# A change to a kernel

A Trainium2 kernel in Tile for eight cores. Each change is traced through the code before it is run; then its result is given, and at the end why.

## The inputs

From the reference program:

~~~python
D_MODEL = 1024
BATCH = 1
SEQ = 1024
DEPTH = 1
RMS_EPS = 1e-6
SSD_D_INNER = 2 * D_MODEL
SSD_HEADDIM = 64
SSD_N_HEADS = SSD_D_INNER // SSD_HEADDIM
SSD_N_GROUPS = 4
SSD_D_STATE = 128
SSD_CONV = 4
SSD_CHUNK = 128
SSD_CONV_DIM = SSD_D_INNER + 2 * SSD_N_GROUPS * SSD_D_STATE
MLSTM_N_HEADS = 4
MLSTM_D_V = 2 * D_MODEL
MLSTM_D_QK = D_MODEL
MLSTM_HEAD_V = MLSTM_D_V // MLSTM_N_HEADS
MLSTM_HEAD_QK = MLSTM_D_QK // MLSTM_N_HEADS
MLSTM_CONV = 4
MLSTM_CHUNK = 128
D_FF = -(-(8 * D_MODEL) // (3 * 256)) * 256
IN_SPLITS = (SSD_D_INNER,
             SSD_CONV_DIM,
             SSD_N_HEADS,
             2 * MLSTM_D_QK,
             MLSTM_D_V,
             MLSTM_D_V,
             2 * MLSTM_N_HEADS,
             2 * D_MODEL)
D_IN_PROJ = sum(IN_SPLITS)
kernel_name = "hybrid_ssd_mlstm_gated_adaln_block"
_first_inputs = setup_float32
_narrow_inputs = setup_float32
~~~

## The kernel

This version passes the check below. Parts that the changes do not touch are left out, as marked.

~~~python
import math
from contextlib import ExitStack
import concourse.bass as bass
import concourse.tile as tile
from concourse import mybir
from concourse.kernels.custom_comms import mesh
from concourse.replica_groups import get_cc_xor_peer_info
BF = mybir.dt.bfloat16
F32 = mybir.dt.float32
ALU = mybir.AluOpType
AF = mybir.ActivationFunctionType
ALL = [list(range(8))]
EPS = 1e-6
N1, N2, N3, N4 = 6, 40, 40, 26
ARENA = 184 * 1024
dt_bytes = {BF: 2, F32: 4}
LN16 = math.log(16.0)
C_Z, C_XS, C_B, C_C, C_DT = 0, 2048, 4096, 4608, 5120
C_Q, C_K, C_V, C_O, C_IF, C_G = 5152, 6176, 7200, 9248, 11296, 11304
def input_shard_spec():
    return {}
def kernel(tc, ins, outs):
    nc = tc.nc
    V, S, P, T = nc.vector, nc.scalar, nc.gpsimd, nc.tensor
    ds = bass.ds
    es = ExitStack()
    E = mybir.EngineType
    ENG = {E.PE, E.Activation, E.DVE, E.Pool}
    def route(arm, rank):
        info = get_cc_xor_peer_info(arm.logical, (arm.logical % 8) ^ rank, node_id_4=arm.node_id_4)
        return dict(pid=info.peer_pid, routing_id=info.peer_routing_id, dma_engine_mask=info.peer_dma_mask)
    def engines_between(arm, src, dst):
        base = arm.logical - arm.logical % 8
        info = get_cc_xor_peer_info(base + src, src ^ dst, node_id_4=arm.node_id_4)
        return bin(info.peer_dma_mask).count("1")
# ... lines 36 to 39 left out
    const = es.enter_context(tc.sbuf_pool(name="const", bufs=1))
# ... lines 41 to 46 left out
    held = {}
    def place(size, top=False):
        spans = sorted(held.values())
        edges = [(0, 0)] + spans + [(ARENA, ARENA)]
        holes = [(a[1], b[0]) for a, b in zip(edges, edges[1:]) if b[0] - a[1] >= size]
        if not holes:
            return None
        return holes[-1][1] - size if top else holes[0][0]
    def at(name, shape, dt, top=False):
        n = dt_bytes[dt]
        for d in shape[1:]:
            n *= d
        n = -(-n // 32) * 32
        off = held.pop("=" + name)[0] if "=" + name in held else place(n, top)
        assert off is not None, (name, n, sorted((v, k) for k, v in held.items()))
        held[name] = (off, off + n)
        return arena.tile(list(shape), dt, name=name, offset=off)
    def reserve(*sizes):
        for name, n in sizes:
            n = -(-n // 32) * 32
            off = place(n)
            held["=" + name] = (off, off + n)
    def rel(*names):
        for name in names:
            del held[name]
    def mm(shape=(128, 512), dt=F32, name="mm"):
        return pp.tile(list(shape), dt, name="mm", tag="mm")
    def sm(shape=(128, 512), dt=F32):
        return psm.tile(list(shape), dt, name="sm", tag="sm")
    def trp(shape=(128, 8, 128), dt=BF):
        return ptr.tile(list(shape), dt, name="tr", tag="tr")
    w_in = ins["w_in"][0].rearrange("(k p) c -> p k c", p=128)
    w_ada = ins["w_ada"][0].rearrange("(k p) c -> p k c", p=128)
    crow8 = const.tile([8, 128], BF, name="crow8")
    nc.sync.dma_start(out=crow8[:], in_=ins["c"][0].rearrange("(k p) -> k p", p=128))
    wada1 = at("wada1", [128, 8, 256], BF)
    nc.sync.dma_start(out=wada1[:], in_=w_ada[:, :, ds(pid * 256, 256)])
    bada = at("bada", [1, 768], BF)
    nc.sync.dma_start(out=bada[:, 0:256], in_=ins["b_ada"][:, ds(pid * 256, 256)])
    x_sb = at("x_sb", [128, 8, 1024], BF)
    xv = ins["x"][0].rearrange("(c p) d -> p c d", p=128)
    for c in range(0, 8, 2):
        nc.sync.dma_start(out=x_sb[:, c:c + 2, :], in_=xv[:, c:c + 2, :])
    for name, n in (("sqa", 2048), ("sqv", 2048), ("dgx", 2048), ("mrow1", 1024), ("mall1", 1024)):
        reserve((name, n))
    reserve(("hT0", 8192), ("gma0", 4096), ("vext0", 2056), ("vw0", 2056), ("hT1", 8192), ("wzo", 8192), ("wg", 4096),
            ("gma1", 4096), ("vext1", 2056), ("vw1", 2056), ("dtm", 2048), ("pair", 12288), ("xsT", 4096),
            ("raw6", 192), ("sp5", 160), ("l5", 160), ("cum", 320), ("dec", 128), ("expA", 128), ("expT", 128),
            ("fnrow", 2048), ("nrow", 256), ("mall2", 2048), ("gb", 1024), ("bg", 32), ("u", 32), ("mc", 32), ("mend", 36),
            ("wst", 32), ("spc", 32), ("emt", 32), ("lft", 32), ("z8", 32), ("ab", 160))
    identf = const.tile([128, 128], F32, name="identf")
    P.memset(identf[:], 0.0)
    P.affine_select(out=identf[:], in_=identf[:], pattern=[[-1, 128]], compare_op=ALU.not_equal, fill=1.0, base=0, channel_multiplier=1)
    ident = const.tile([128, 128], BF, name="ident")
    V.tensor_copy(ident[:], identf[:])
    nhalf = const.tile([128, 8], F32, name="nhalf")
    P.memset(nhalf[:], -0.5)
    onesf = const.tile([128, 128], F32, name="onesf")
    P.memset(onesf[:], 1.0)
    ones = const.tile([128, 128], BF, name="ones")
    P.memset(ones[:], 1.0)
    triuf = const.tile([128, 128], F32, name="triuf")
    P.affine_select(out=triuf[:], in_=onesf[:], pattern=[[1, 128]], compare_op=ALU.is_ge, fill=0.0, base=0, channel_multiplier=-1)
    triu = const.tile([128, 128], BF, name="triu")
    V.tensor_copy(triu[:], triuf[:])
    strict = const.tile([128, 128], BF, name="strict")
    P.affine_select(out=strict[:], in_=onesf[:], pattern=[[-1, 128]], compare_op=ALU.is_ge, fill=0.0, base=-1, channel_multiplier=1)
    nl16 = const.tile([128, 1], F32, name="nl16")
    P.memset(nl16[:], -LN16)
    cps = trp((128, 8))
    T.transpose(cps[:], crow8[:], ident[0:8, 0:8])
    cact = const.tile([128, 8], BF, name="cact")
    S.activation(cact[:], cps[:], AF.Silu)
    m1 = sm((1, 256))
    for k in range(8):
        T.matmul(m1[:], lhsT=cact[:, k:k + 1], rhs=wada1[:, k, :], start=k == 0, stop=k == 7)
    mrow1 = at("mrow1", [1, 256], F32)
    V.tensor_add(mrow1[:], m1[:], bada[:, 0:256])
    mall1 = at("mall1", [8, 256], F32)
    mesh.tile_mesh_allgather_device(tc, mall1[:], mrow1[:], "R p f -> S (R p) f", replica_groups=ALL)
    gate = const.tile([1, 4], F32, name="gate")
    nc.sync.dma_start(out=gate[0:1, 0:1], in_=mrow1[0:1, 0:1])
    def load_w(name, segs, n):
        t = at(name, [128, 8, n], BF)
        o = 0
        for off, w in segs:
            nc.sync.dma_start(out=t[:, :, o:o + w], in_=w_in[:, :, ds(off, w)])
            o += w
        return t
    hd = pid // 2
    par = pid % 2
    wv6 = load_w("wv6", [(C_V + pid * 256, 256), (C_DT + pid * 4, 4), (C_IF + 4 + hd, 1), (C_IF + hd, 1)], 262)
    prow = const.tile([1, 16], BF, name="prow")
    nc.sync.dma_start(out=prow[:, 0:4], in_=ins["ssd_dt_bias"][:, ds(pid * 4, 4)])
    nc.sync.dma_start(out=prow[:, 4:5], in_=ins["mlstm_if_bias"][:, ds(4 + hd, 1)])
    nc.sync.dma_start(out=prow[:, 5:6], in_=ins["mlstm_if_bias"][:, ds(hd, 1)])
    nc.sync.dma_start(out=prow[:, 6:10], in_=ins["ssd_a_log"][:, ds(pid * 4, 4)])
    drow = const.tile([1, 4], BF, name="drow")
    nc.sync.dma_start(out=drow[:], in_=ins["ssd_d"][:, ds(pid * 4, 4)])
    wbc = load_w("wbc", [(C_B + par * 512 + hd * 128, 128)], 128)
    cw = at("cw", [5, 5, 128], BF)
# ... lines 148 to 159 left out
    fnrow = at("fnrow", [1, 1024], BF)
    nc.sync.dma_start(out=fnrow[:], in_=ins["final_norm_w"][:].unsqueeze(0))
    nrow = at("nrow", [32, 128], BF)
# ... lines 163 to 166 left out
    ssx = const.tile([128, 8], F32, name="ssx")
    rsx = const.tile([128, 8], F32, name="rsx")
# ... lines 169 to 171 left out
    def stats(c, on_dve):
        if on_dve:
            V.scalar_tensor_tensor(sqv[:], x_sb[:, c, :], 1.0, x_sb[:, c, :], op0=ALU.mult, op1=ALU.mult, accum_out=ssx[:, c:c + 1])
        else:
            S.activation(sqa[:], x_sb[:, c, :], AF.Square, accum_out=ssx[:, c:c + 1])
    def rstd_x(hf):
        hs = slice(4 * hf, 4 * hf + 4)
        V.tensor_scalar(rsx[:, hs], ssx[:, hs], 1.0 / 1024, EPS, op0=ALU.mult, op1=ALU.add)
        P.tensor_tensor(rsx[:, hs], rsx[:, hs], nhalf[:, 0:4], op=ALU.pow)
    def diag_x(hf):
        for c in range(4 * hf, 4 * hf + 4):
            V.tensor_scalar(dgx[:, c, :], ident[:], rsx[:, c:c + 1], None, op0=ALU.mult)
    hT = [at("hT%d" % hf, [128, 8, 512], BF) for hf in range(2)]
    def x_t(hf, k):
        tp = mm((128, 4, 128)) if k % 2 else trp((128, 4, 128), F32)
        for j in range(4):
            T.matmul(tp[:, j, :], lhsT=x_sb[:, 4 * hf + j, k * 128:(k + 1) * 128], rhs=dgx[:, 4 * hf + j, :], start=True, stop=True)
        return tp[:].rearrange("p c t -> p (c t)")
    def x_evac(hf, k, tpf, on_dve):
        dst = hT[hf][:, k, :]
        if on_dve:
            V.tensor_scalar(dst, tpf, sc1[:, k:k + 1], sh1[:, k:k + 1], op0=ALU.mult, op1=ALU.add)
        else:
            S.activation(dst, tpf, AF.Identity, scale=sc1[:, k:k + 1], bias=sh1[:, k:k + 1])
# ... lines 196 to 202 left out
    sh1 = const.tile([128, 8], F32, name="sh1")
    V.tensor_copy(sh1[:].rearrange("p (r j) -> p j r", j=2), mps[:, :, 0:4])
    sc1 = const.tile([128, 8], F32, name="sc1")
# ... lines 206 to 220 left out
    par = const.tile([128, 16], F32, name="par")
# ... lines 222 to 224 left out
    dcol = const.tile([128, 4], F32, name="dcol")
# ... lines 226 to 240 left out
    wtiles = []
    done = [0]
    def pump(cap):
        while len(wtiles) < len(plan) and len(wtiles) - done[0] < cap:
            i = len(wtiles)
            src, a, b = plan[i]
            if place(a * b * 2, True) is None:
                return
            t = at("w%d" % i, [128, a, b], BF, True)
            nc.sync.dma_start(out=t[:], in_=src)
            wtiles.append(t)
    def used(n=1, cap=N4):
        for _ in range(n):
            rel("w%d" % done[0])
            done[0] += 1
        pump(cap)
# ... lines 257 to 262 left out
        ps = mm()
# ... lines 264 to 275 left out
    cwc = const.tile([128, 5, 6], F32, name="cwc")
# ... lines 277 to 280 left out
    nwc = const.tile([128, 32], F32, name="nwc")
    diagd = const.tile([128, 2, 128], BF, name="diagd")
    def conv_params():
        cwp = trp((128, 5, 6))
        for b in range(5):
            T.transpose(cwp[:, b, 0:5], cw[:, b, :], ident[0:5, 0:5])
        V.tensor_copy(cwc[:, :, 0:5], cwp[:, :, 0:5])
        for (_, _, ci, _) in blocks:
            P.affine_select(out=dgc[:, ci], in_=cwc[:, ci, 0:4].unsqueeze(2).broadcast_to([128, 4, 128]),
                            pattern=[[0, 4], [1, 128]], compare_op=ALU.is_equal, fill=0.0, base=0, channel_multiplier=-1)
        P.affine_select(out=diagd[:].rearrange("p b (j e) -> p (b j) e", e=64), in_=dcol[:].unsqueeze(2).broadcast_to([128, 4, 64]),
                        pattern=[[0, 2], [64, 2], [1, 64]], compare_op=ALU.is_equal, fill=0.0, base=0, channel_multiplier=-1)
    def proj_block(i, halves=(0, 1)):
        wt, bi, ci, dst = blocks[i]
        pre = pres[i]
        for hf in halves:
            ps = mm()
            for k in range(8):
                T.matmul(ps[:], lhsT=wt[:, k, bi * 128:(bi + 1) * 128], rhs=hT[hf][:, k, :], start=k == 0, stop=k == 7)
            V.tensor_copy(pre[:, 4 + hf * 512:4 + (hf + 1) * 512], ps[:])
    def conv_dve(i):
        wt, bi, ci, dst = blocks[i]
        pre = pres[i]
        acc = at("acc%d" % i, [128, 1024], BF)
        tmp = at("tmp%d" % i, [128, 1024], BF)
        V.tensor_scalar(acc[:], pre[:, 4:1028], cwc[:, ci, 3:4], cwc[:, ci, 4:5], op0=ALU.mult, op1=ALU.add)
        V.tensor_scalar(tmp[:], pre[:, 2:1026], cwc[:, ci, 1:2], None, op0=ALU.mult)
        V.tensor_add(acc[:], acc[:], tmp[:])
        V.scalar_tensor_tensor(acc[:], pre[:, 3:1027], cwc[:, ci, 2:3], acc[:], op0=ALU.mult, op1=ALU.add)
        V.scalar_tensor_tensor(acc[:], pre[:, 1:1025], cwc[:, ci, 0:1], acc[:], op0=ALU.mult, op1=ALU.add)
        return lambda: S.activation(dst, acc[:], AF.Silu)
    def conv_block(i):
        wt, bi, ci, dst = blocks[i]
        pre = pres[i]
        for hf in range(2):
            ps = trp((128, 512), F32)
            for s in range(4):
                T.matmul(ps[:], lhsT=dgc[:, ci, s, :], rhs=pre[:, 1 + s + hf * 512:513 + s + hf * 512], start=s == 0, stop=s == 3)
            S.activation(dst[:, hf * 512:(hf + 1) * 512], ps[:], AF.Silu, bias=cwc[:, ci, 4:5])
    A = TOT = None
    coef = const.tile([128, 5], F32, name="coef")
# ... lines 322 to 326 left out
    A, TOT = cum[:, 0], cum[:, 1]
# ... lines 328 to 346 left out
    def gs1():
        S.activation(coef[:, 0:4], par[:, 6:10], AF.Exp)
        V.tensor_scalar(coef[:, 0:4], coef[:, 0:4], -1.0, None, op0=ALU.mult)
        t5 = raw6[:, :, 0:5]
        V.tensor_scalar(raw6[:, :, 4:5], raw6[:, :, 4:5], -1.0, None, op0=ALU.mult)
        V.scalar_tensor_tensor(ab[:], t5, -1.0, t5, op0=ALU.mult, op1=ALU.max)
        S.activation(ab[:], ab[:], AF.Exp, scale=-1.0)
        S.activation(ab[:], ab[:], AF.Ln, bias=1.0)
        V.scalar_tensor_tensor(sp5[:], t5, 0.0, ab[:], op0=ALU.max, op1=ALU.add)
        V.tensor_tensor(l5[:], sp5[:], coef[:].unsqueeze(1).broadcast_to([128, 8, 5]), op=ALU.mult)
# ... lines 357 to 372 left out
    def gs_dr():
        for c in range(8):
            P.affine_select(out=gma[c // 4][:, c % 4], in_=l5[:, c, 0:4].unsqueeze(2).broadcast_to([128, 4, 128]),
                            pattern=[[0, 4], [1, 128]], compare_op=ALU.is_ge, fill=0.0, base=0, channel_multiplier=-1)
    def gs_dm(cs):
        for c in cs:
            gmf = gma[c // 4][:, c % 4].rearrange("p h l -> p (h l)")
            dm = sm()
            T.matmul(dm[:], lhsT=strict[:], rhs=gmf, start=True, stop=True)
            S.activation(gmf, dm[:], AF.Exp)
    def gs3():
        for hf in range(2):
            up = sm((1, 512))
            for j in range(4):
                T.transpose(up[:, j * 128:(j + 1) * 128], u[:, hf * 4 + j:hf * 4 + j + 1], identf[:])
            V.tensor_tensor_scan(mrow[:, hf * 512:(hf + 1) * 512], up[:], z8[0:1, 0:1].broadcast_to([1, 512]),
                                 0.0 if hf == 0 else mrow[:, 511:512], op0=ALU.max, op1=ALU.max)
    def gs4():
        for hf in range(2):
            mb = sm((128, 4, 128))
            T.matmul(mb[:].rearrange("p a b -> p (a b)"), lhsT=onesf[0:1, :], rhs=mrow[:, hf * 512:(hf + 1) * 512], start=True, stop=True)
            V.tensor_copy(mend[:, 1 + hf * 4:5 + hf * 4], mb[:, :, 127])
            dtf = at("dtf%d" % hf, [128, 4, 128], F32)
            V.tensor_tensor(dtf[:], mb[:], u[:, hf * 4:hf * 4 + 4].unsqueeze(2).broadcast_to([128, 4, 128]), op=ALU.subtract)
            P.affine_select(out=dtf[:], in_=dtf[:], pattern=[[0, 4], [1, 128]], compare_op=ALU.is_ge, fill=1e30, base=0, channel_multiplier=-1)
            for j in range(4):
                c = hf * 4 + j
                S.activation(wib[:, c, :], mb[:, j, :], AF.Exp, scale=-1.0, bias=mend[:, c:c + 1])
            S.activation(dtm[:, hf * 4:hf * 4 + 4, :], dtf[:], AF.Exp, scale=-1.0, bias=nl16[:])
        V.tensor_sub(wst[:], u[:], mend[:, 1:9])
        S.activation(wst[:], wst[:], AF.Exp, bias=nl16[:])
        V.tensor_sub(spc[:], mend[:, 0:8], mend[:, 1:9])
        S.activation(spc[:], spc[:], AF.Exp)
    def gs5():
        mcp = sm((128, 8))
        for c in range(8):
            T.transpose(mcp[:, c:c + 1], mrow[:, c * 128:(c + 1) * 128], identf[0:1, 0:1])
        V.tensor_copy(mc[:], mcp[:])
        V.tensor_add(emt[:], bg[:], mc[:])
        S.activation(emt[:], emt[:], AF.Exp, scale=-1.0)
    def gs6():
        for c in range(7):
            V.tensor_scalar(vw[c // 4][:, c % 4, :], vext[c // 4][:, c % 4, :], wst[:, c:c + 1], None, op0=ALU.mult)
    mall2 = at("mall2", [8, 512], F32)
    sh2 = const.tile([128, 8], F32, name="sh2")
    sc2 = const.tile([128, 8], F32, name="sc2")
    def mod2a():
        m2 = sm((1, 512))
        for k in range(8):
            T.matmul(m2[:], lhsT=cact[:, k:k + 1], rhs=wada2[:, k, :], start=k == 0, stop=k == 7)
        mrow2 = at("mrow2", [1, 512], F32)
        V.tensor_add(mrow2[:], m2[:], bada[:, 256:768])
        mesh.tile_mesh_allgather_device(tc, mall2[:], mrow2[:], "R p f -> S (R p) f", replica_groups=ALL)
    def mod2b():
        gbc = at("gbc", [128, 3, 1024], BF)
        mps2 = sm((128, 4, 8))
        for j in range(4):
            T.transpose(mps2[:, j, :], mall2[:, j * 128:(j + 1) * 128], identf[0:8, 0:8])
        V.tensor_copy(sh2[:].rearrange("p (r j) -> p j r", j=4), mps2[:, :, 2:4])
        V.tensor_scalar(sc2[:].rearrange("p (r j) -> p j r", j=4), mps2[:, :, 4:6], 1.0, None, op0=ALU.add)
        nps = sm((128, 32), BF)
        T.transpose(nps[:], nrow[:], ident[0:32, 0:32])
        V.tensor_copy(nwc[:, 0:16], nps[:, 0:16])
        V.tensor_scalar(nwc[:, 16:32], nps[:, 16:32], 0.5, None, op0=ALU.mult)
        gb = at("gb", [8, 512], BF)
        V.tensor_copy(gb[:], mall2[:])
        for i in range(2):
            for hf in range(2):
                ps = sm()
                r = (0, 6)[i] + hf
                T.matmul(ps[:], lhsT=ident[0:8, r:r + 1].broadcast_to([8, 128]), rhs=gb[:], start=True, stop=True)
                S.activation(gbc[:, i, hf * 512:(hf + 1) * 512], ps[:], AF.Copy, scale=(0.5, 1.0)[i])
        for hf in range(2):
            ps = sm()
            T.matmul(ps[:], lhsT=ones[0:1, :], rhs=fnrow[:, hf * 512:(hf + 1) * 512], start=True, stop=True)
            S.copy(gbc[:, 2, hf * 512:(hf + 1) * 512], ps[:])
        return gbc
    cbm = at("cbm", [128, 8, 128], BF)
    def cb_all():
        for hf in range(2):
            cb = sm((128, 4, 128))
            for j in range(4):
                c = hf * 4 + j
                T.matmul(cb[:, j, :], lhsT=bT[:, c * 128:(c + 1) * 128], rhs=cT[:, c * 128:(c + 1) * 128], start=True, stop=True)
            V.tensor_tensor(cbm[:, hf * 4:hf * 4 + 4, :], cb[:], triu[:].unsqueeze(1).broadcast_to([128, 4, 128]), op=ALU.mult)
    def exchange():
        with tc.collective(replica_groups=ALL, shared_outs=[pair[:]], sems=1, stream="pair") as cc:
            for arm in tc.SwitchCoreId([E.Pool]):
                r = arm.logical % 8
                for to in (r ^ 1, r):
                    cc.remote_dma(pair[:, r % 2], mine[:], remote_sem=cc.sems[0], **route(arm, to))
                n = engines_between(arm, r ^ 1, r) + engines_between(arm, r, r)
                cc.wait_inc(cc.sems[0], n, acquire=[pair[:]])
    def gates(c2):
        ps = mm()
        for j in range(2):
            c = c2 * 2 + j
            for k in range(8):
                T.matmul(ps[:, j * 256:(j + 1) * 256], lhsT=hT[c // 4][:, k, c % 4 * 128:c % 4 * 128 + 128], rhs=wg[:, k, :],
                         start=(k == 0 and j == 0), stop=k == 7, skip_group_check=True)
        S.activation(gsend[:, 2 * c2:2 * c2 + 2, :], ps[:].rearrange("p (a b) -> p a b", a=2), AF.Tanh, scale=0.5)
    gsend = at("gsend", [128, 8, 256], BF)
    gs1()
    gs_dr()
# ... lines 477 to 506 left out
    def scale_q():
        for b in range(2):
            V.tensor_mul(qs[:, b].rearrange("p c l -> p (c l)"), qT[b], wib[:].rearrange("p c l -> p (c l)"))
        rel("wib")
    rel("dgc", "pre0", "pre1", "pre2", "pre3", "pre4", "mine", "wv6", "wbc", "wxs", "wqk", "cw")
    rel("acc0", "tmp0", "acc3", "tmp3", "bada", "wada2", "mrow2")
    ysend = at("ysend", [128, 8, 258], BF)
# ... lines 514 to 520 left out
    def stage0(c):
        cs = slice(c * 128, (c + 1) * 128)
# ... lines 523 to 525 left out
        zs = mix2.tile([128, 256], BF, name="zs")
        S.activation(zs[:], zo[:, 0:256], AF.Silu)
        to = mix3.tile([128, 256], BF, name="to")
        S.activation(to[:], zo[:, 256:512], AF.Tanh, scale=0.5)
        tp = trp()
# ... lines 531 to 535 left out
        bk = mix3.tile([128, 5, 128], BF, name="bk")
        S.copy(bk[:], tp[:, 0:5, :])
        xv = bk[:, 0:2, :].rearrange("p b (h e) -> p (b h) e", e=64)
        xdt = mix2.tile([128, 4, 64], BF, name="xdt")
        P.tensor_tensor(xdt[:], xv, sp5[:, c, 0:4].unsqueeze(2).broadcast_to([128, 4, 64]), op=ALU.mult)
        xd = mix2.tile([128, 4, 64], BF, name="xd")
        P.tensor_tensor(xd[:], xv, dec[:, c, :].unsqueeze(2).broadcast_to([128, 4, 64]), op=ALU.mult)
        gm = gma[c // 4][:, c % 4]
        V.tensor_tensor(gm, gma[c // 4][:, c % 4], cbm[:, c, :].unsqueeze(1).broadcast_to([128, 4, 128]), op=ALU.mult)
        st[c] = (zs, to, bk, xdt, xd, gm)
    def ssd(c):
        cs = slice(c * 128, (c + 1) * 128)
        zs, to, bk, xdt, xd, gm = st[c]
        yd = sm((128, 512))
        for b in range(2):
            T.matmul(yd[:, b * 128:(b + 1) * 128], lhsT=xsT[:, b, cs], rhs=diagd[:, b, :], start=b == 0, stop=False, skip_group_check=True)
        for h in range(4):
            T.matmul(yd[:, h * 64:(h + 1) * 64], lhsT=gm[:, h, :], rhs=xdt[:, h, :], start=False, stop=h == 3, skip_group_check=True)
        y1 = mix2.tile([128, 256], BF, name="y1")
        if c > 0:
            T.matmul(yd[:, 256:512], lhsT=cT[:, cs], rhs=hstb[:], start=False, stop=True, skip_group_check=True)
        if c < 7:
            sn = sm((128, 256))
            T.matmul(sn[:], lhsT=bk[:, 2, :], rhs=xd[:].rearrange("p h e -> p (h e)"), start=True, stop=True)
            if c == 0:
                V.tensor_copy(hst[:], sn[:])
            else:
                hsc = mix2.tile([128, 256], F32, name="hsc")
                P.tensor_tensor(hsc[:].rearrange("p (h e) -> p h e", e=64), hst[:].rearrange("p (h e) -> p h e", e=64),
                                expT[:, c, :].unsqueeze(2).broadcast_to([128, 4, 64]), op=ALU.mult)
                V.tensor_tensor(hst[:], hsc[:], sn[:], op=ALU.add)
            S.copy(hstb[:], hst[:])
        if c > 0:
            yo = mix2.tile([128, 4, 64], F32, name="yo")
            V.tensor_tensor(yo[:], yd[:, 256:512].rearrange("p (h e) -> p h e", e=64), expA[:, c, :].unsqueeze(2).broadcast_to([128, 4, 64]), op=ALU.mult)
            V.tensor_tensor(y1[:], yd[:, 0:256], yo[:].rearrange("p h e -> p (h e)"), op=ALU.add)
        else:
            V.tensor_copy(y1[:], yd[:, 0:256])
        V.tensor_mul(ysend[:, c, 0:256], y1[:], zs[:])
        sqo = mix2.tile([128, 256], BF, name="sq", tag="sq")
        S.activation(sqo[:], ysend[:, c, 0:256], AF.Square, accum_out=ysend[:, c, 256:258].bitcast(F32))
    def mlstm(c):
        cs = slice(c * 128, (c + 1) * 128)
        zs, to, bk, xdt, xd, gm = st.pop(c)
        stp = sm((128, 128))
        for b in range(2):
            T.matmul(stp[:], lhsT=kT[b][:, cs], rhs=qT[b][:, cs], start=b == 0, stop=b == 1)
        pst = mix2.tile([128, 128], BF, name="pst")
        V.tensor_tensor(pst[:], stp[:], dtm[:, c, :], op=ALU.mult)
        cns = []
        if c < 7:
            for b in range(2):
                cn = sm((128, 257))
                T.matmul(cn[:], lhsT=bk[:, 3 + b, :], rhs=vw[c // 4][:, c % 4, :], start=True, stop=True)
                cns.append(cn)
        nm = mm((128, 257))
        T.matmul(nm[:], lhsT=pst[:], rhs=vext[c // 4][:, c % 4, :], start=True, stop=c == 0)
        if c > 0:
            for b in range(2):
                T.matmul(nm[:], lhsT=qs[:, b, c, :], rhs=cstb[:, b, :], start=False, stop=b == 1)
        for b, cn in enumerate(cns):
            if c == 0:
                V.tensor_copy(cst[:, b, :], cn[:])
            else:
                V.scalar_tensor_tensor(cst[:, b, :], cst[:, b, :], spc[:, c:c + 1], cn[:], op0=ALU.mult, op1=ALU.add)
        if c < 7:
            S.copy(cstb[:], cst[:])
        rd = mix2.tile([128, 1], F32, name="rd")
        V.tensor_scalar(rd[:], nm[:, 256:257], -1.0, emt[:, c:c + 1], op0=ALU.mult, op1=ALU.max)
        V.tensor_scalar(rd[:], nm[:, 256:257], rd[:], None, op0=ALU.max)
        V.reciprocal(rd[:], rd[:])
        hn = mix2.tile([128, 256], BF, name="hn")
        S.activation(hn[:], nm[:, 0:256], AF.Copy, scale=rd[:])
        sqm = mix2.tile([128, 256], BF, name="sq", tag="sq")
        S.activation(sqm[:], hn[:], AF.Square, accum_out=msend[:, c, 256:258].bitcast(F32))
        V.scalar_tensor_tensor(msend[:, c, 0:256], to[:], 1.0, hn[:], op0=ALU.add, op1=ALU.mult)
    I32 = mybir.dt.int32
    yrec = mrec = grec = None
    for i in range(10):
        if i < 8:
            stage0(i)
        if 1 <= i < 9:
# ... lines 618 to 620 left out
            if i == 8:
                mesh.tile_mesh_alltoall_device(tc, yrec[:].bitcast(I32), ysend[:].bitcast(I32), replica_groups=ALL)
        if i == 4:
            rel("hT0", "gma0")
            yrec = at("yrec", [128, 8, 258], BF)
            grec = at("grec", [128, 8, 256], BF)
        if i in (3, 8):
# ... lines 628 to 630 left out
        if i == 5:
            rel("vext0", "vw0")
            mrec = at("mrec", [128, 8, 258], BF)
            pump(N3)
    mesh.tile_mesh_alltoall_device(tc, mrec[:].bitcast(I32), msend[:].bitcast(I32), replica_groups=ALL)
    gates(3)
    mesh.tile_mesh_alltoall_device(tc, grec[:], gsend[:], replica_groups=ALL)
    rel("gma1", "xsT", "ysend", "hT1", "wzo", "wg")
    gbc = mod2b()
    nc.sync.dma_start(out=gate[0:1, 1:2], in_=mrec[0:1, 0, 256:258].bitcast(F32))
    rel("fnrow", "nrow", "mall2", "gb")
    rel("raw6", "sp5", "l5", "cum", "dec", "expA", "expT", "bg", "u", "mc", "mend", "wst", "spc", "emt", "lft", "z8", "ab")
    rel("cbm", "gsend")
    rel("vext1", "pair", "dtm", "vw1", "qs", "msend", "hst", "hstb", "cst", "cstb")
    reserve(("xown", 2048), ("tgf0", 1024), ("tgf1", 1024), ("yT", 4096), ("mT", 4096), ("gp", 4096), ("mg1", 2048), ("mg2", 2048), ("mgT", 2048), ("x1", 4096), ("x1b", 2048),
            ("xg0", 2048), ("xg1", 2048), ("junk", 2048), ("h2T", 2048), ("act", 5632), ("actT", 5632), ("xo", 2048), ("x2_0", 2048),
            ("x2_1", 2048), ("s1", 32), ("s4", 32), ("ss2", 32), ("r2", 32), ("dg2", 256), ("ss3", 32), ("r3", 32))
    xown = at("xown", [128, 1024], BF)
    nc.sync.dma_start(out=xown[:], in_=ins["x"][0, ds(pid * 128, 128), :])
    pump(N4)
    man = tc.manual_schedule(engines=ENG)
    man.__enter__()
    s1 = at("s1", [128, 1], F32)
    V.tensor_reduce(s1[:], yrec[:, :, 256:258].bitcast(F32).rearrange("p r o -> p (r o)"), axis=mybir.AxisListType.X, op=ALU.add)
    V.tensor_scalar(s1[:], s1[:], 1.0 / 2048, EPS, op0=ALU.mult, op1=ALU.add)
    P.tensor_tensor(s1[:], s1[:], nhalf[:, 0:1], op=ALU.pow)
    yT = at("yT", [128, 16, 128], BF)
    mT = at("mT", [128, 16, 128], BF)
    def to_chan(dst, rec, ncol):
        for q in range(4):
            tp = trp((128, 4, 128))
            for j in range(4):
                b = q * 4 + j
                T.transpose(tp[:, j, :], rec[:, b // 2, (b % 2) * 128:(b % 2) * 128 + 128], ident[:])
            V.tensor_tensor(dst[:, q * 4:q * 4 + 4, :], tp[:], nwc[:, ncol + q * 4:ncol + q * 4 + 4].unsqueeze(2).broadcast_to([128, 4, 128]), op=ALU.mult)
    to_chan(yT, yrec, 0)
    os_ = [mm(), mm()]
    for b in range(16):
        for hf in range(2):
            T.matmul(os_[hf][:], lhsT=yT[:, b, :], rhs=wtiles[b // 2][:, b % 2, hf * 512:(hf + 1) * 512], start=b == 0, stop=b == 15)
        if b % 2 == 1:
            used()
    s4 = at("s4", [128, 4], F32)
    V.tensor_reduce(s4[:], mrec[:, :, 256:258].bitcast(F32).rearrange("p (h r) o -> p h (r o)", r=2), axis=mybir.AxisListType.X, op=ALU.add)
    V.tensor_scalar(s4[:], s4[:], 1.0 / 512, EPS, op0=ALU.mult, op1=ALU.add)
    P.tensor_tensor(s4[:], s4[:], nhalf[:, 0:4], op=ALU.pow)
    for h in range(4):
        V.tensor_scalar(mrec[:, 2 * h:2 * h + 2, 0:256], mrec[:, 2 * h:2 * h + 2, 0:256], s4[:, h:h + 1], None, op0=ALU.mult)
    to_chan(mT, mrec, 16)
    gp = at("gp", [128, 8, 256], BF)
    V.tensor_scalar(gp[:], grec[:], 1.0, None, op0=ALU.add)
    grf = gp[:].rearrange("p r f -> p (r f)")
    mg1 = at("mg1", [128, 1024], BF)
    for hf in range(2):
        hs = slice(hf * 512, (hf + 1) * 512)
        V.scalar_tensor_tensor(mg1[:, hs], os_[hf][:], s1[:], grf[:, hs], op0=ALU.mult, op1=ALU.mult)
    mg2 = at("mg2", [128, 1024], BF)
    mgT = at("mgT", [128, 8, 128], BF)
    om = [mm(), mm()]
    for hf in range(2):
        for b in range(16):
            T.matmul(om[hf][:], lhsT=mT[:, b, :], rhs=wtiles[8 + b // 2][:, b % 2, hf * 512:(hf + 1) * 512], start=b == 0, stop=b == 15)
        hs = slice(hf * 512, (hf + 1) * 512)
        V.tensor_tensor(mg2[:, hs], om[hf][:], grf[:, 1024 + hf * 512:1024 + (hf + 1) * 512], op=ALU.mult)
        V.tensor_add(mg2[:, hs], mg2[:, hs], mg1[:, hs])
    rel("yT", "mT", "gp", "mg1")
    used(8, 0)
    og = at("og", [128, 7, 1024], BF)
    pump(N4)
    x1 = at("x1", [128, 1024], F32)
    ow = [mm(), sm()]
    def mg_t(hf):
        tp = trp((128, 4, 128))
        for j in range(4):
            T.transpose(tp[:, j, :], mg2[:, hf * 512 + j * 128:hf * 512 + (j + 1) * 128], ident[:])
        S.copy(mgT[:, hf * 4:hf * 4 + 4, :], tp[:])
    mg_t(0)
    for hf in range(2):
        for b in range(4):
            T.matmul(ow[hf][:], lhsT=mgT[:, b, :], rhs=wtiles[16 + b // 2][:, b % 2, hf * 512:(hf + 1) * 512], start=b == 0, stop=False)
    used(2)
    mg_t(1)
    ss2 = at("ss2", [128, 2], F32)
    junk = at("junk", [128, 1024], BF)
    x1b = at("x1b", [128, 1024], BF)
    for hf in range(2):
        hs = slice(hf * 512, (hf + 1) * 512)
        for b in range(4, 8):
            T.matmul(ow[hf][:], lhsT=mgT[:, b, :], rhs=wtiles[16 + b // 2][:, b % 2, hf * 512:(hf + 1) * 512], start=False, stop=b == 7)
        xg = at("xg%d" % hf, [128, 512], F32)
        V.tensor_tensor(xg[:], ow[hf][:], gbc[:, 0, hs], op=ALU.mult)
        V.tensor_add(x1b[:, hs], xg[:], xown[:, hs])
        S.activation(junk[:, hs], x1b[:, hs], AF.Square, accum_out=ss2[:, hf:hf + 1])
        P.tensor_tensor(x1[:, hs], xg[:], xown[:, hs], op=ALU.add)
    used(2)
    def rstd_of(ss, name):
        r = at(name, [128, 1], F32)
        V.tensor_add(r[:], ss[:, 0:1], ss[:, 1:2])
        V.tensor_scalar(r[:], r[:], 1.0 / 1024, EPS, op0=ALU.mult, op1=ALU.add)
        P.tensor_tensor(r[:], r[:], nhalf[:, 0:1], op=ALU.pow)
        return r
    r2 = rstd_of(ss2, "r2")
    dg2 = at("dg2", [128, 128], BF)
    V.tensor_scalar(dg2[:], ident[:], r2[:], None, op0=ALU.mult)
    P.memset(og[:], 0.0)
    h2T = at("h2T", [128, 8, 128], BF)
    for hf in range(2):
        tp = trp((128, 4, 128), F32)
        for j in range(4):
            k = hf * 4 + j
            T.matmul(tp[:, j, :], lhsT=x1b[:, k * 128:(k + 1) * 128], rhs=dg2[:], start=True, stop=True)
        for j in range(4):
            k = hf * 4 + j
            if j % 2 == 0:
                V.tensor_scalar(h2T[:, k, :], tp[:, j, :], sc2[:, k:k + 1], sh2[:, k:k + 1], op0=ALU.mult, op1=ALU.add)
            else:
                S.activation(h2T[:, k, :], tp[:, j, :], AF.Identity, scale=sc2[:, k:k + 1], bias=sh2[:, k:k + 1])
    tgs = [at("tgf%d" % i, [128, 512], BF) for i in range(2)]
    act = at("act", [128, 2816], BF)
    actT = at("actT", [128, 22, 128], BF)
    def act_t(j):
        nb = 4 if j < 5 else 2
        tp = trp((128, 4, 128))
        for b in range(nb):
            T.transpose(tp[:, b, :], act[:, j * 512 + b * 128:j * 512 + (b + 1) * 128], ident[:])
        S.copy(actT[:, j * 4:j * 4 + nb, :], tp[:, 0:nb, :])
    for j in range(6):
        n = 512 if j < 5 else 256
        w4 = wtiles[20 + 4 * j:24 + 4 * j]
        pg, pu = mm(), sm()
        for k in range(8):
            T.matmul(pg[:, 0:n], lhsT=h2T[:, k, :], rhs=w4[k // 4][:, k % 4, :], start=k == 0, stop=k == 7)
        used(2)
        for k in range(8):
            T.matmul(pu[:, 0:n], lhsT=h2T[:, k, :], rhs=w4[2 + k // 4][:, k % 4, :], start=k == 0, stop=k == 7)
        used(2)
        js = slice(j * 512, j * 512 + n)
        tg = tgs[j % 2]
        S.activation(tg[:, 0:n], pg[:, 0:n], AF.Silu)
        V.tensor_tensor(act[:, js], tg[:, 0:n], pu[:, 0:n], op=ALU.mult)
        if j > 0:
            act_t(j - 1)
    of = [mm(), mm()]
    ss3 = at("ss3", [128, 2], F32)
    for hf in range(2):
        hs = slice(hf * 512, (hf + 1) * 512)
        for i in range(22):
            if hf == 0 and i == 16:
                act_t(5)
            T.matmul(of[hf][:], lhsT=actT[:, i, :], rhs=wtiles[44 + i // 2][:, i % 2, hs], start=i == 0, stop=i == 21)
        x2 = at("x2_%d" % hf, [128, 512], F32)
        V.tensor_tensor(x2[:], of[hf][:], gbc[:, 1, hs], op=ALU.mult)
        V.tensor_add(x1[:, hs], x1[:, hs], x2[:])
        S.activation(junk[:, hs], x1[:, hs], AF.Square, accum_out=ss3[:, hf:hf + 1])
    used(11)
    rel("act", "actT", "h2T", "x1b", "mgT", "mg2", "xg0", "xg1")
    r3 = rstd_of(ss3, "r3")
    xo = at("xo", [128, 1024], BF)
    V.scalar_tensor_tensor(xo[:], x1[:], r3[:], gbc[:, 2, :], op0=ALU.mult, op1=ALU.mult)
    with tc.collective(replica_groups=ALL, shared_outs=[og[:]], sems=1) as cc:
        for arm in tc.SwitchCoreId([E.Pool]):
            r = arm.logical % 8
            if r:
                cc.remote_dma(og[:, r - 1, :], xo[:], remote_sem=cc.sems[0], **route(arm, 0))
            else:
                cc.wait_entry_barrier(synchronizes=[])
                cc.wait_inc(cc.sems[0], sum(engines_between(arm, q, 0) for q in range(1, 8)), acquire=[og[:]])
    nc.sync.dma_start(out=outs[0][0, 0:128, :], in_=xo[:])
    nc.sync.dma_start(out=outs[0][0, 128:1024, :].rearrange("(r p) d -> p r d", p=128), in_=og[:])
    man.__exit__(None, None, None)
    es.close()
~~~

## The check

Each version is built for the chip and then run in the instruction-level simulator with its race detector on. The run must end, and the outputs must be finite and agree with the reference within bounds. A version can fail by a data race, a semaphore race, a deadlock, NaN or inf, wrong values, a read of memory that it has not written, or a refusal by the build. The simulator fills memory that was never written with NaN and refuses most reads of bytes that still belong to an earlier tile. Tile gives a tile its slot at its first write; tiles of one tag take their slots in the order in which the code first writes them, while other ready work may be reordered; a deadlock over slots is found when the kernel is built.

## Change 1, to the kernel above

~~~diff
--- before.py
+++ after.py
@@ -111,6 +111,8 @@
     V.tensor_copy(triu[:], triuf[:])
     strict = const.tile([128, 128], BF, name="strict")
     P.affine_select(out=strict[:], in_=onesf[:], pattern=[[-1, 128]], compare_op=ALU.is_ge, fill=0.0, base=-1, channel_multiplier=1)
+    epsx = const.tile([128, 1], F32, name="epsx")
+    P.memset(epsx[:], EPS)
     nl16 = const.tile([128, 1], F32, name="nl16")
     P.memset(nl16[:], -LN16)
     cps = trp((128, 8))
@@ -424,7 +426,6 @@
         V.tensor_add(mrow2[:], m2[:], bada[:, 256:768])
         mesh.tile_mesh_allgather_device(tc, mall2[:], mrow2[:], "R p f -> S (R p) f", replica_groups=ALL)
     def mod2b():
-        gbc = at("gbc", [128, 3, 1024], BF)
         mps2 = sm((128, 4, 8))
         for j in range(4):
             T.transpose(mps2[:, j, :], mall2[:, j * 128:(j + 1) * 128], identf[0:8, 0:8])
@@ -436,17 +437,16 @@
         V.tensor_scalar(nwc[:, 16:32], nps[:, 16:32], 0.5, None, op0=ALU.mult)
         gb = at("gb", [8, 512], BF)
         V.tensor_copy(gb[:], mall2[:])
-        for i in range(2):
-            for hf in range(2):
-                ps = sm()
-                r = (0, 6)[i] + hf
-                T.matmul(ps[:], lhsT=ident[0:8, r:r + 1].broadcast_to([8, 128]), rhs=gb[:], start=True, stop=True)
-                S.activation(gbc[:, i, hf * 512:(hf + 1) * 512], ps[:], AF.Copy, scale=(0.5, 1.0)[i])
-        for hf in range(2):
-            ps = sm()
+        return gb
+    def bcast(i, hf):
+        ps = sm()
+        if i < 2:
+            r = (0, 6)[i] + hf
+            T.matmul(ps[:], lhsT=ident[0:8, r:r + 1].broadcast_to([8, 128]), rhs=gb[:], start=True, stop=True)
+            S.activation(gbc[:, i, hf * 512:(hf + 1) * 512], ps[:], AF.Copy, scale=(0.5, 1.0)[i])
+        else:
             T.matmul(ps[:], lhsT=ones[0:1, :], rhs=fnrow[:, hf * 512:(hf + 1) * 512], start=True, stop=True)
             S.copy(gbc[:, 2, hf * 512:(hf + 1) * 512], ps[:])
-        return gbc
     cbm = at("cbm", [128, 8, 128], BF)
     def cb_all():
         for hf in range(2):
@@ -573,7 +573,11 @@
             V.tensor_copy(y1[:], yd[:, 0:256])
         V.tensor_mul(ysend[:, c, 0:256], y1[:], zs[:])
         sqo = mix2.tile([128, 256], BF, name="sq", tag="sq")
-        S.activation(sqo[:], ysend[:, c, 0:256], AF.Square, accum_out=ysend[:, c, 256:258].bitcast(F32))
+        if c == 7:
+            V.scalar_tensor_tensor(sqo[:], ysend[:, c, 0:256], 1.0, ysend[:, c, 0:256], op0=ALU.mult, op1=ALU.mult,
+                                   accum_out=ysend[:, c, 256:258].bitcast(F32))
+        else:
+            S.activation(sqo[:], ysend[:, c, 0:256], AF.Square, accum_out=ysend[:, c, 256:258].bitcast(F32))
     def mlstm(c):
         cs = slice(c * 128, (c + 1) * 128)
         zs, to, bk, xdt, xd, gm = st.pop(c)
@@ -636,103 +640,113 @@
     gates(3)
     mesh.tile_mesh_alltoall_device(tc, grec[:], gsend[:], replica_groups=ALL)
     rel("gma1", "xsT", "ysend", "hT1", "wzo", "wg")
-    gbc = mod2b()
+    gb = mod2b()
+    gbc = at("gbc", [128, 3, 1024], BF)
     nc.sync.dma_start(out=gate[0:1, 1:2], in_=mrec[0:1, 0, 256:258].bitcast(F32))
-    rel("fnrow", "nrow", "mall2", "gb")
     rel("raw6", "sp5", "l5", "cum", "dec", "expA", "expT", "bg", "u", "mc", "mend", "wst", "spc", "emt", "lft", "z8", "ab")
-    rel("cbm", "gsend")
+    rel("cbm", "gsend", "mall2", "nrow")
     rel("vext1", "pair", "dtm", "vw1", "qs", "msend", "hst", "hstb", "cst", "cstb")
-    reserve(("xown", 2048), ("tgf0", 1024), ("tgf1", 1024), ("yT", 4096), ("mT", 4096), ("gp", 4096), ("mg1", 2048), ("mg2", 2048), ("mgT", 2048), ("x1", 4096), ("x1b", 2048),
-            ("xg0", 2048), ("xg1", 2048), ("junk", 2048), ("h2T", 2048), ("act", 5632), ("actT", 5632), ("xo", 2048), ("x2_0", 2048),
-            ("x2_1", 2048), ("s1", 32), ("s4", 32), ("ss2", 32), ("r2", 32), ("dg2", 256), ("ss3", 32), ("r3", 32))
+    reserve(("xown", 2048), ("tgf0", 1024), ("tgf1", 1024), ("yT", 4096), ("mT", 4096), ("gp", 4096), ("mg1", 2048), ("mg2", 2048), ("mgT", 2048),
+            ("x1b", 2048), ("junk", 2048), ("h2T", 2048), ("act", 5632), ("actT", 5632), ("us", 2080), ("xo", 2048),
+            ("s1", 32), ("s4", 32), ("ss2", 32), ("r2", 32), ("dg2", 256), ("ss3", 32), ("r7", 32), ("r3", 32))
     xown = at("xown", [128, 1024], BF)
     nc.sync.dma_start(out=xown[:], in_=ins["x"][0, ds(pid * 128, 128), :])
     pump(N4)
     man = tc.manual_schedule(engines=ENG)
     man.__enter__()
+    AX = mybir.AxisListType.X
+    yT = at("yT", [128, 16, 128], BF)
+    mT = at("mT", [128, 16, 128], BF)
+    def to_chan(dst, rec, ncol, q):
+        tp = trp((128, 4, 128))
+        for j in range(4):
+            b = q * 4 + j
+            T.transpose(tp[:, j, :], rec[:, b // 2, (b % 2) * 128:(b % 2) * 128 + 128], ident[:])
+        V.tensor_tensor(dst[:, q * 4:q * 4 + 4, :], tp[:], nwc[:, ncol + q * 4:ncol + q * 4 + 4].unsqueeze(2).broadcast_to([128, 4, 128]), op=ALU.mult)
+    def scale_w(i, row):
+        V.tensor_tensor(wtiles[i][:], wtiles[i][:], gbc[:, row, :].unsqueeze(1).broadcast_to([128, 2, 1024]), op=ALU.mult)
+    for q in range(4):
+        to_chan(yT, yrec, 0, q)
     s1 = at("s1", [128, 1], F32)
-    V.tensor_reduce(s1[:], yrec[:, :, 256:258].bitcast(F32).rearrange("p r o -> p (r o)"), axis=mybir.AxisListType.X, op=ALU.add)
+    V.tensor_reduce(s1[:], yrec[:, :, 256:258].bitcast(F32).rearrange("p r o -> p (r o)"), axis=AX, op=ALU.add)
     V.tensor_scalar(s1[:], s1[:], 1.0 / 2048, EPS, op0=ALU.mult, op1=ALU.add)
     P.tensor_tensor(s1[:], s1[:], nhalf[:, 0:1], op=ALU.pow)
-    yT = at("yT", [128, 16, 128], BF)
-    mT = at("mT", [128, 16, 128], BF)
-    def to_chan(dst, rec, ncol):
-        for q in range(4):
-            tp = trp((128, 4, 128))
-            for j in range(4):
-                b = q * 4 + j
-                T.transpose(tp[:, j, :], rec[:, b // 2, (b % 2) * 128:(b % 2) * 128 + 128], ident[:])
-            V.tensor_tensor(dst[:, q * 4:q * 4 + 4, :], tp[:], nwc[:, ncol + q * 4:ncol + q * 4 + 4].unsqueeze(2).broadcast_to([128, 4, 128]), op=ALU.mult)
-    to_chan(yT, yrec, 0)
+    s4 = at("s4", [128, 4], F32)
+    V.tensor_reduce(s4[:], mrec[:, :, 256:258].bitcast(F32).rearrange("p (h r) o -> p h (r o)", r=2), axis=AX, op=ALU.add)
+    V.tensor_scalar(s4[:], s4[:], 1.0 / 512, EPS, op0=ALU.mult, op1=ALU.add)
+    P.tensor_tensor(s4[:], s4[:], nhalf[:, 0:4], op=ALU.pow)
+    for h in range(4):
+        V.tensor_scalar(mrec[:, 2 * h:2 * h + 2, 0:256], mrec[:, 2 * h:2 * h + 2, 0:256], s4[:, h:h + 1], None, op0=ALU.mult)
+    gp = at("gp", [128, 8, 256], BF)
+    mg1 = at("mg1", [128, 1024], BF)
     os_ = [mm(), mm()]
     for b in range(16):
         for hf in range(2):
             T.matmul(os_[hf][:], lhsT=yT[:, b, :], rhs=wtiles[b // 2][:, b % 2, hf * 512:(hf + 1) * 512], start=b == 0, stop=b == 15)
+        if b in (3, 4):
+            bcast(0, b - 3)
+        if b in (9, 11, 13, 14):
+            to_chan(mT, mrec, 16, {9: 0, 11: 1, 13: 2, 14: 3}[b])
         if b % 2 == 1:
             used()
-    s4 = at("s4", [128, 4], F32)
-    V.tensor_reduce(s4[:], mrec[:, :, 256:258].bitcast(F32).rearrange("p (h r) o -> p h (r o)", r=2), axis=mybir.AxisListType.X, op=ALU.add)
-    V.tensor_scalar(s4[:], s4[:], 1.0 / 512, EPS, op0=ALU.mult, op1=ALU.add)
-    P.tensor_tensor(s4[:], s4[:], nhalf[:, 0:4], op=ALU.pow)
-    for h in range(4):
-        V.tensor_scalar(mrec[:, 2 * h:2 * h + 2, 0:256], mrec[:, 2 * h:2 * h + 2, 0:256], s4[:, h:h + 1], None, op0=ALU.mult)
-    to_chan(mT, mrec, 16)
-    gp = at("gp", [128, 8, 256], BF)
     V.tensor_scalar(gp[:], grec[:], 1.0, None, op0=ALU.add)
     grf = gp[:].rearrange("p r f -> p (r f)")
-    mg1 = at("mg1", [128, 1024], BF)
+    scale_w(16, 0)
     for hf in range(2):
         hs = slice(hf * 512, (hf + 1) * 512)
         V.scalar_tensor_tensor(mg1[:, hs], os_[hf][:], s1[:], grf[:, hs], op0=ALU.mult, op1=ALU.mult)
+    for i in (17, 18, 19):
+        scale_w(i, 0)
     mg2 = at("mg2", [128, 1024], BF)
     mgT = at("mgT", [128, 8, 128], BF)
+    def mg_t(hf):
+        tp = trp((128, 4, 128))
+        for j in range(4):
+            T.transpose(tp[:, j, :], mg2[:, hf * 512 + j * 128:hf * 512 + (j + 1) * 128], ident[:])
+        S.copy(mgT[:, hf * 4:hf * 4 + 4, :], tp[:])
+    ow = [sm(), sm()]
+    for hf in range(2):
+        T.matmul(ow[hf][:], lhsT=ident[:], rhs=xown[:, hf * 512:(hf + 1) * 512], start=True, stop=False, skip_group_check=True)
     om = [mm(), mm()]
     for hf in range(2):
         for b in range(16):
             T.matmul(om[hf][:], lhsT=mT[:, b, :], rhs=wtiles[8 + b // 2][:, b % 2, hf * 512:(hf + 1) * 512], start=b == 0, stop=b == 15)
+            if hf == 1 and b == 9:
+                mg_t(0)
         hs = slice(hf * 512, (hf + 1) * 512)
         V.tensor_tensor(mg2[:, hs], om[hf][:], grf[:, 1024 + hf * 512:1024 + (hf + 1) * 512], op=ALU.mult)
         V.tensor_add(mg2[:, hs], mg2[:, hs], mg1[:, hs])
     rel("yT", "mT", "gp", "mg1")
     used(8, 0)
-    og = at("og", [128, 7, 1024], BF)
+    og = at("og", [128, 7, 1030], BF)
+    P.memset(og[:], 0.0)
     pump(N4)
-    x1 = at("x1", [128, 1024], F32)
-    ow = [mm(), sm()]
-    def mg_t(hf):
-        tp = trp((128, 4, 128))
-        for j in range(4):
-            T.transpose(tp[:, j, :], mg2[:, hf * 512 + j * 128:hf * 512 + (j + 1) * 128], ident[:])
-        S.copy(mgT[:, hf * 4:hf * 4 + 4, :], tp[:])
-    mg_t(0)
+    PIECES = ((0, 0, 512), (1, 0, 256), (1, 256, 512))
     for hf in range(2):
         for b in range(4):
-            T.matmul(ow[hf][:], lhsT=mgT[:, b, :], rhs=wtiles[16 + b // 2][:, b % 2, hf * 512:(hf + 1) * 512], start=b == 0, stop=False)
+            T.matmul(ow[hf][:], lhsT=mgT[:, b, :], rhs=wtiles[16 + b // 2][:, b % 2, hf * 512:(hf + 1) * 512], start=False, stop=False, skip_group_check=True)
     used(2)
     mg_t(1)
-    ss2 = at("ss2", [128, 2], F32)
+    ss2 = at("ss2", [128, 4], F32)
     junk = at("junk", [128, 1024], BF)
     x1b = at("x1b", [128, 1024], BF)
-    for hf in range(2):
-        hs = slice(hf * 512, (hf + 1) * 512)
+    for i, (hf, a, e) in enumerate(PIECES):
+        cs = slice(hf * 512 + a, hf * 512 + e)
         for b in range(4, 8):
-            T.matmul(ow[hf][:], lhsT=mgT[:, b, :], rhs=wtiles[16 + b // 2][:, b % 2, hf * 512:(hf + 1) * 512], start=False, stop=b == 7)
-        xg = at("xg%d" % hf, [128, 512], F32)
-        V.tensor_tensor(xg[:], ow[hf][:], gbc[:, 0, hs], op=ALU.mult)
-        V.tensor_add(x1b[:, hs], xg[:], xown[:, hs])
-        S.activation(junk[:, hs], x1b[:, hs], AF.Square, accum_out=ss2[:, hf:hf + 1])
-        P.tensor_tensor(x1[:, hs], xg[:], xown[:, hs], op=ALU.add)
+            T.matmul(ow[hf][:, a:e], lhsT=mgT[:, b, :], rhs=wtiles[16 + b // 2][:, b % 2, cs], start=False, stop=b == 7, skip_group_check=True)
+        S.activation(junk[:, cs], ow[hf][:, a:e], AF.Square, accum_out=ss2[:, i:i + 1])
+        V.tensor_copy(x1b[:, cs], ow[hf][:, a:e])
+        if i == 1:
+            V.tensor_scalar(ss2[:, 3:4], ss2[:, 0:1], ss2[:, 1:2], 1024 * EPS, op0=ALU.add, op1=ALU.add)
     used(2)
-    def rstd_of(ss, name):
-        r = at(name, [128, 1], F32)
-        V.tensor_add(r[:], ss[:, 0:1], ss[:, 1:2])
-        V.tensor_scalar(r[:], r[:], 1.0 / 1024, EPS, op0=ALU.mult, op1=ALU.add)
-        P.tensor_tensor(r[:], r[:], nhalf[:, 0:1], op=ALU.pow)
-        return r
-    r2 = rstd_of(ss2, "r2")
+    r2 = at("r2", [128, 1], F32)
+    V.tensor_scalar(r2[:], ss2[:, 2:3], ss2[:, 3:4], 1.0 / 1024, op0=ALU.add, op1=ALU.mult)
+    P.tensor_tensor(r2[:], r2[:], nhalf[:, 0:1], op=ALU.pow)
     dg2 = at("dg2", [128, 128], BF)
     V.tensor_scalar(dg2[:], ident[:], r2[:], None, op0=ALU.mult)
-    P.memset(og[:], 0.0)
+    for i in (1, 2):
+        for hf in range(2):
+            bcast(i, hf)
     h2T = at("h2T", [128, 8, 128], BF)
     for hf in range(2):
         tp = trp((128, 4, 128), F32)
@@ -754,6 +768,7 @@
         for b in range(nb):
             T.transpose(tp[:, b, :], act[:, j * 512 + b * 128:j * 512 + (b + 1) * 128], ident[:])
         S.copy(actT[:, j * 4:j * 4 + nb, :], tp[:, 0:nb, :])
+    fold = {2: (44, 45, 46), 3: (47, 48, 49), 4: (50, 51, 52), 5: (53, 54)}
     for j in range(6):
         n = 512 if j < 5 else 256
         w4 = wtiles[20 + 4 * j:24 + 4 * j]
@@ -768,34 +783,53 @@
         tg = tgs[j % 2]
         S.activation(tg[:, 0:n], pg[:, 0:n], AF.Silu)
         V.tensor_tensor(act[:, js], tg[:, 0:n], pu[:, 0:n], op=ALU.mult)
+        for i in fold.get(j, ()):
+            scale_w(i, 1)
         if j > 0:
             act_t(j - 1)
     of = [mm(), mm()]
-    ss3 = at("ss3", [128, 2], F32)
-    for hf in range(2):
-        hs = slice(hf * 512, (hf + 1) * 512)
-        for i in range(22):
-            if hf == 0 and i == 16:
+    ss3 = at("ss3", [128, 1], F32)
+    us = at("us", [128, 1030], BF)
+    xo = at("xo", [128, 1024], BF)
+    r3 = at("r3", [128, 1], F32)
+    r7 = at("r7", [128, 7], F32)
+    S.activation(r3[:], nhalf[:, 0:1], AF.Square)
+    S.activation(r3[:], r3[:], AF.Sqrt)
+    for i, (hf, a, e) in enumerate(PIECES):
+        cs = slice(hf * 512 + a, hf * 512 + e)
+        if i < 2:
+            T.matmul(of[hf][:], lhsT=ident[:], rhs=x1b[:, hf * 512:(hf + 1) * 512], start=True, stop=False, skip_group_check=True)
+        for b in range(22):
+            if i == 0 and b == 16:
                 act_t(5)
-            T.matmul(of[hf][:], lhsT=actT[:, i, :], rhs=wtiles[44 + i // 2][:, i % 2, hs], start=i == 0, stop=i == 21)
-        x2 = at("x2_%d" % hf, [128, 512], F32)
-        V.tensor_tensor(x2[:], of[hf][:], gbc[:, 1, hs], op=ALU.mult)
-        V.tensor_add(x1[:, hs], x1[:, hs], x2[:])
-        S.activation(junk[:, hs], x1[:, hs], AF.Square, accum_out=ss3[:, hf:hf + 1])
+            T.matmul(of[hf][:, a:e], lhsT=actT[:, b, :], rhs=wtiles[44 + b // 2][:, b % 2, cs], start=False, stop=b == 21, skip_group_check=True)
+        S.activation(junk[:, cs], of[hf][:, a:e], AF.Square, accum_out=us[:, 1024 + 2 * i:1026 + 2 * i].bitcast(F32))
+        V.tensor_tensor(us[:, cs], of[hf][:, a:e], gbc[:, 2, cs], op=ALU.mult)
+        ps = slice(cs.start, 1030 if i == 2 else cs.stop)
+        with tc.collective(replica_groups=ALL, shared_outs=[og[:, :, ps]], sems=1, stream="out%d" % i) as cc:
+            for arm in tc.SwitchCoreId([E.Pool]):
+                r = arm.logical % 8
+                if r:
+                    cc.remote_dma(og[:, r - 1, ps], us[:, ps], remote_sem=cc.sems[0], **route(arm, 0))
+                else:
+                    cc.wait_entry_barrier(synchronizes=[])
+                    cc.wait_inc(cc.sems[0], sum(engines_between(arm, q, 0) for q in range(1, 8)), acquire=[og[:, :, ps]])
     used(11)
-    rel("act", "actT", "h2T", "x1b", "mgT", "mg2", "xg0", "xg1")
-    r3 = rstd_of(ss3, "r3")
-    xo = at("xo", [128, 1024], BF)
-    V.scalar_tensor_tensor(xo[:], x1[:], r3[:], gbc[:, 2, :], op0=ALU.mult, op1=ALU.mult)
-    with tc.collective(replica_groups=ALL, shared_outs=[og[:]], sems=1) as cc:
-        for arm in tc.SwitchCoreId([E.Pool]):
-            r = arm.logical % 8
-            if r:
-                cc.remote_dma(og[:, r - 1, :], xo[:], remote_sem=cc.sems[0], **route(arm, 0))
-            else:
-                cc.wait_entry_barrier(synchronizes=[])
-                cc.wait_inc(cc.sems[0], sum(engines_between(arm, q, 0) for q in range(1, 8)), acquire=[og[:]])
-    nc.sync.dma_start(out=outs[0][0, 0:128, :], in_=xo[:])
-    nc.sync.dma_start(out=outs[0][0, 128:1024, :].rearrange("(r p) d -> p r d", p=128), in_=og[:])
+    V.tensor_reduce(ss3[:], us[:, 1024:1030].bitcast(F32), axis=AX, op=ALU.add)
+    S.activation(r3[:], ss3[:], AF.Sqrt, scale=1.0 / 1024, bias=epsx[:])
+    V.reciprocal(r3[:], r3[:])
+    V.tensor_scalar(xo[:], us[:, 0:1024], r3[:], None, op0=ALU.mult)
+    o = outs[0][0].rearrange("(r p) d -> p r d", p=128)
+    nc.sync.dma_start(out=o[:, 0, :], in_=xo[:])
+    V.tensor_reduce(r7[:], og[:, :, 1024:1030].bitcast(F32), axis=AX, op=ALU.add)
+    S.activation(r7[:], r7[:], AF.Sqrt, scale=1.0 / 1024, bias=epsx[:])
+    V.reciprocal(r7[:], r7[:])
+    for q in range(7):
+        if q < 5:
+            V.tensor_scalar(og[:, q, 0:1024], og[:, q, 0:1024], r7[:, q:q + 1], None, op0=ALU.mult)
+        else:
+            S.activation(og[:, q, 0:1024], og[:, q, 0:1024], AF.Copy, scale=r7[:, q:q + 1])
+    for a, e in ((0, 1), (1, 3), (3, 5), (5, 6), (6, 7)):
+        nc.sync.dma_start(out=o[:, 1 + a:1 + e, :], in_=og[:, a:e, 0:1024])
     man.__exit__(None, None, None)
     es.close()
~~~

### Trace

1. Hunks in order:
 - `epsx`: new const [128,1] F32, Pool memset.
 - `mod2b` loses its six broadcasts and returns `gb`; `bcast(i, hf)` does one on an `sm` bank.
 - `ssd`: for c == 7 the square-sum moves from ScalarE to VectorE.
 - `gbc` is allocated after `mod2b`; `fnrow` and `gb` stay held; the reserve list drops `x1`, `xg*`, `x2_*` and gains `us`, `r7`.
 - `to_chan` goes per q, with the mT parts inside the `os_` loop; `scale_w` multiplies weights 16–19 by `gbc` row 0.
 - `ow` becomes two `sm` banks seeded with `xown`; `mg_t(0)` moves into the `om` loop; `og` grows to [128,7,1030] and its memset moves up.
 - `PIECES` splits the second half of `ow` and `of`; `ss2` becomes [128,4].
 - `fold` scales weights 44–54 by row 1; `of` is seeded with `x1b`.
 - The final collective becomes three, streams `out0`–`out2`; normalisation is done after arrival.

2. Names. Is `gb` in `bcast` bound when called? `gb = mod2b()` binds it in `kernel` before `bcast(0, 0)`, and `gbc` follows at once. The later `ps = slice(...)` is separate from the local `ps = sm()` in `bcast`. `fnrow` is read by `bcast(2, hf)` and no longer appears in a `rel`. `mall2` and `nrow` are released after `mod2b`, their last reader.

3. c == 7 accumulator. The output `ysend[:, c, 256:258].bitcast(F32)` is one fp32 at byte 512 of a 516-byte row, so it is aligned. `stats` uses the same VectorE form with an fp32 accumulator. It is written before the alltoall at i == 8, which follows `ssd(7)` as far as the printed loop shows (part of that loop is left out). No fault follows.

4. `os_` loop. VectorE order: four yT evacuations, s1, s4, four `mrec` scalings, then mT evacuations at b = 9, 11, 13, 14. The transposes of `mrec` wait for the scalings, which wait for the `mrec` exchange issued earlier. None of these waits for the finished `os_`. After b = 3 and 4, `bcast(0, 0)` and `bcast(0, 1)` fill `gbc` row 0 through ScalarE, with scale 0.5. `scale_w(16, 0)` comes later and reads exactly that row. No cycle.

5. Do `wtiles[16..19]` exist in the list when `scale_w` is reached? At that point `done` = 8, so 12 live tiles are needed; the cap is 26. Each is 4096 bytes, 48 KiB. New reserve: about 45 KiB; plus `gbc` 6144, `yrec` and `mrec` 4128 each, `grec` 4096, `fnrow` 2048, `gb` 1024: near 66 KiB of 184. There is ample room.

6. `ow`. `ow = [sm(), sm()]` follows the two `bcast(0, *)` tiles, whose readers are ScalarE copies already in order. At least two `sm` slots exist, because `cns` holds two at once. Until `ow` is last read, no other `sm()` is called: `mg_t` uses `trp`, `om` uses `mm`. Seed: `start=True` over all 512 columns, later matmuls `start=False`. The Trainium skill's PSUM page says a matmul without the first flag adds where the bit is set, so xown + sum results. Each half has its own bank, so neither seed clears the other's bits.

7. `mg_t(0)` at hf == 1, b == 9 reads `mg2[:, 0:512]`. Its two VectorE writes are at the end of hf == 0, earlier in program order. VectorE before that: scale 16, mg1, scales 17–19. `om` needs an `mm` slot of `os_`, freed by mg1; mg1 needs PE's finished `os_`. The chain ends.

8. `og` size: 7·1030·2 = 14420, rounded 14432. The released yT, mT, gp, mg1 total 14336, 96 bytes fewer. Can it be placed? `used(8, 0)` frees eight 4096-byte tiles without refilling, and the dropped reservations leave about 10 KiB more. Four neighbouring tiles suffice. Exact offsets depend on left-out lines, so contiguity is likely rather than shown. Rows of 2060 bytes divide by 4, so the fp32 view holds.

9. `PIECES`. For i = 1, columns 0:256 of `ow[1]` finish and are read while i = 2 writes 256:512 of the same bank. The tile is one tensor, and Tile serialises accesses of two engines to one bank. `ss2[:, 3:4]` = ss2[0] + ss2[1] + 1024·EPS at i == 1, then r2 = (ss2[2] + ss2[3])/1024 to the power −0.5: the old mean plus EPS. All four columns are written before they are read.

10. `gbc` rows 1 and 2 are written after dg2, by `bcast` on `sm` banks that `ow` has left. Row 1 is first read by `scale_w(44, 1)` at j = 2; row 2 by the `us` product. At j = 2, `done` is 32 and index 46 needs 15 live tiles; j = 3 needs 14, j = 4 needs 13, j = 5 needs 11. All are under 26 and under the roughly 28 that fit.
 Could VectorE wait on a DMA that waits on VectorE? A tile's slot at that time was freed by matmuls of j ≤ the present one, or by earlier ones; those of the loop need h2T, their own weights and the `mm` or `sm` slots freed by their earlier readers. The scaling is queued after the product. No loop. The lists cover 44–54 once each.

11. `of`. i = 0 seeds `of[0]`, i = 1 seeds all 512 columns of `of[1]`, and i = 2 adds to 256:512 with bits still set. `act_t(5)` precedes b = 16, while index 20 first needs it. The sum equals x1 + gate·ffn; the residual is now bf16 and the weights are rounded after scaling, small against a bf16 output.

12. `us`: 1030·2 = 2060, rounded 2080, matching the reserve. Squares land in 1024:1030 in three fp32 slots. `out0` sends 0:512, `out1` 512:768, `out2` 768:1030, so all three sums travel in the last piece after being written. The slices are disjoint on both sides.

13. Collectives. On core 0 Pool waits for out0, then out1, then out2; the senders issue in the same order, and each send needs that core's `us`. The `og` memset precedes them on Pool. Each has its own stream and its own `cc.sems[0]`, and the count is per collective. How the builder keeps the three streams' semaphores apart is not printed; the kernel already uses a separate stream for `pair`. No shared counter appears in the lines.

14. Tail. `r7` reduces [128,7,3] to [128,7]. On cores other than 0 `og` is zero: sqrt(EPS) via `bias=epsx[:]` is about 1e-3, its reciprocal 1000, and 0·1000 = 0, finite. r3 is warmed with Square of −0.5, giving 0.25, then Sqrt, then overwritten. Core 0's reads of `og` follow the three acquires, which together cover every column. The output slices cover rows 1..7 once.

15. Weighing: no certain fault was met. Residual risks are the placement of `og` and the three concurrent output streams. The riskiest new access is the read of `og[:, :, 1024:1030]`; `acquire=[og[:, :, ps]]` with `ps` reaching 1030 at i == 2 closes it. The forecast is that the version will pass.

Verdict before the run: it passes the check (chance of passing: 80 in 100).

### Result

The version produced NaN or inf.

~~~text
concourse.bass_interp.WorkerFailure: Worker process crashed during simulation: 3 (exit code 1), 4 (exit code 1), 5 (exit code 1), 6 (exit code 1), 7 (exit code 1), 8 (exit code 1)
Worker 3 raised bass_rust.NonfiniteError: us_3539 has 3 nan elements, 0.0089456106870229%
(The other workers' errors are in this exception's `raised`, and on stderr.)
~~~

## Why change 1 failed

Another version passed the same check. Against the failing version:

~~~diff
--- before.py
+++ after.py
@@ -810,7 +810,7 @@
             for arm in tc.SwitchCoreId([E.Pool]):
                 r = arm.logical % 8
                 if r:
-                    cc.remote_dma(og[:, r - 1, ps], us[:, ps], remote_sem=cc.sems[0], **route(arm, 0))
+                    cc.remote_dma(og[:, r - 1, ps].bitcast(I32), us[:, ps].bitcast(I32), remote_sem=cc.sems[0], **route(arm, 0))
                 else:
                     cc.wait_entry_barrier(synchronizes=[])
                     cc.wait_inc(cc.sems[0], sum(engines_between(arm, q, 0) for q in range(1, 8)), acquire=[og[:, :, ps]])
~~~

The message names `us` and 3 NaN elements on worker 3; workers 4 to 8 crashed too, but their errors are not printed. Over the three pieces, `accum_out=us[:, 1024 + 2 * i:1026 + 2 * i].bitcast(F32)` puts three fp32 sums in each row of the bf16 tile `us`; that the NaN count is also three is a coincidence, because the tile has 128 rows. Each sum is two bf16 halves. The low half holds fp32 mantissa bits, which for some values read as a bf16 pattern with all exponent bits set: a NaN although the fp32 sum is finite. The send `cc.remote_dma(og[:, r - 1, ps], us[:, ps], ...)` at i = 2 covers 768:1030 and reads those halves as bf16. The percentage fits: 3 / 0.0089456 % is about 33536 = 128·262, exactly that slice. So the three elements are chance low halves over 128·3 sums; 1 in 256 patterns predicts about 1.5.

The rule that the message and the repair together point to is that a source is tested for finiteness in the dtype it is read as. The repair's `.bitcast(I32)` on both sides makes the same bytes integers, so the test does not apply; it silences the check and moves identical data.

On a chip only the checker objects: the copy has the same dtype on both sides, and the receiver reads `og[:, :, 1024:1030].bitcast(F32)`.

The trace in hindsight. Steps 12 and 15 went wrong. Step 12 recounted `us` as "three fp32 slots" and noted that "all three sums travel in the last piece", but did not ask under which dtype `us[:, ps]` is read; the finiteness of the fp32 value was taken for finiteness of its halves. Step 15 then named the `og` read as the riskiest access, whose `bitcast(F32)` is sound.

The printed code showed the need. Before the change, every exchange that carries such sums is retyped: `yrec[:].bitcast(I32), ysend[:].bitcast(I32)` and the same for `mrec`, `msend`, while `gsend`, pure bf16, goes without it. The new send mixes both kinds and lacks the cast.

Step 13 said Pool on core 0 waits for out0, then out1, then out2; by default `cc.wait_inc` holds no engine, and that core's later reads and writes of the `og` columns in `acquire=` wait for the count.

To carry over. When fp32 values are packed into a bf16 tile, check the dtype of every later read of those bytes, transfers included. A bf16 read of an fp32 half can be NaN to the simulator, and the `bitcast(I32)` on the existing exchanges marks where that was avoided.
